# A change to a kernel

A Trainium2 kernel in raw Bass for eight cores. Each change is traced through the code before it is run; then its result is given, and at the end why.

## The inputs

From the reference program:

~~~python
D_MODEL = 1024
BATCH = 4
SEQ = 4096
DEPTH = 1
PLE_DIM = 256
HEAD_DIM = 64
DILATED_CFG = ((128, 1), (512, 4), (2048, 16))
N_GROUPS = 3
HEADS_PER_GROUP = 8
ATT_HEADS = N_GROUPS * HEADS_PER_GROUP
ATT_QKV = ATT_HEADS * HEAD_DIM
ATT_OUT = HEADS_PER_GROUP * HEAD_DIM
ROT_DIM = HEAD_DIM // 4
ROPE_THETA = 500000.0
GLA_HEADS = 4
GLA_DK = 128
GLA_DV = 256
GLA_KEY = GLA_HEADS * GLA_DK
GLA_VAL = GLA_HEADS * GLA_DV
GLA_GATE_RANK = 16
GLA_TAU = 16.0
GLA_CHUNK = 64
EPS = 1e-6
IN_SPLITS = (ATT_QKV, ATT_QKV, ATT_QKV, ATT_OUT,
             GLA_KEY, GLA_KEY, GLA_VAL, GLA_GATE_RANK, GLA_VAL,
             D_MODEL, D_MODEL)
IN_COLS = sum(IN_SPLITS)
def setup_inputs(seed: int = 0) -> dict:
    key = jax.random.key(seed)
    ks = jax.random.split(key, 18)
    f32 = jnp.float32
    def nrm(k, shape, fan_in):
        return jax.random.normal(k, shape, f32) * (fan_in ** -0.5)
    def gain(k, shape):
        return 1.0 + 0.1 * jax.random.normal(k, shape, f32)
    return {
        "x": jax.random.normal(ks[0], (BATCH, SEQ, D_MODEL), f32),
        "p": jax.random.normal(ks[1], (DEPTH, BATCH, SEQ, PLE_DIM), f32),
        "positions": jnp.broadcast_to(jnp.arange(SEQ, dtype=jnp.int32), (BATCH, SEQ)),
        "norm_g": gain(ks[2], (DEPTH, D_MODEL)),
        "w_in": nrm(ks[3], (DEPTH, D_MODEL, IN_COLS), D_MODEL),
        "qk_norm_q": gain(ks[4], (DEPTH, HEAD_DIM)),
        "qk_norm_k": gain(ks[5], (DEPTH, HEAD_DIM)),
        "gla_gate_w2": nrm(ks[6], (DEPTH, GLA_GATE_RANK, GLA_KEY), GLA_GATE_RANK),
        "gla_gate_b": 0.1 * jax.random.normal(ks[7], (DEPTH, GLA_KEY), f32),
        "gla_norm_g": gain(ks[8], (DEPTH, GLA_DV)),
        "w_att_proj": nrm(ks[9], (DEPTH, ATT_OUT, D_MODEL), ATT_OUT),
        "w_gla_proj": nrm(ks[10], (DEPTH, GLA_VAL, D_MODEL), GLA_VAL),
        "w_out": nrm(ks[11], (DEPTH, D_MODEL, D_MODEL), D_MODEL),
        "ple_norm_g": gain(ks[12], (DEPTH, D_MODEL)),
        "w_ple_gate": nrm(ks[13], (DEPTH, D_MODEL, D_MODEL), D_MODEL),
        "w_ple": nrm(ks[14], (DEPTH, PLE_DIM, D_MODEL), PLE_DIM),
    }
~~~

## The kernel

This version passes the check below. Parts that the changes do not touch are left out, as marked.

~~~python
import numpy as np
import ml_dtypes
import concourse.bass as bass
import concourse.mybir as mybir
from concourse.bass_utils import run_bass_kernel_spmd
F32 = mybir.dt.float32
BF16 = mybir.dt.bfloat16
I32 = mybir.dt.int32
AF = mybir.ActivationFunctionType
ALU = mybir.AluOpType
AX = mybir.AxisListType
NPBF = ml_dtypes.bfloat16
# ... lines 13 to 16 left out
C_QA, C_KA, C_VA, C_ZA, C_QG, C_KG, C_VG, C_GLR, C_ZG, C_GA, C_GB = (
# ... lines 18 to 57 left out
        groups.append(lst)
    return groups, NB
GRP, NB = _schedule()
ALLB = [b for g in GRP for b in g]
NTILE = ALLB[-1].qt + 1
OWN_THROUGH = [sum(1 for b in ALLB[:i + 1] if not b.halo) for i in range(NB)]
FREED_BY = {}
for _b in ALLB:
    FREED_BY[_b.kt] = ("k_free", _b.n + 1)
    FREED_BY[_b.vt] = ("v_free", _b.n + 1)
    if not _b.halo:
        FREED_BY[_b.qt] = ("q_free", _b.m + 1)
TILE_DONE = [FREED_BY[_t] for _b in ALLB for _t in ([_b.kt] if _b.halo else [_b.kt, _b.qt])]
GROUP_START = [0, len(GRP[0]), len(GRP[0]) + len(GRP[1]), NB]
def iterations():
    for i in range(NB + 4):
        a = ALLB[i] if i < NB else None
        b = ALLB[i - 2] if 0 <= i - 2 < NB else None
        c = ALLB[i - 3] if 0 <= i - 3 < NB and not ALLB[i - 3].halo else None
        e = ALLB[i - 4] if i - 4 >= GROUP_START[2] and not ALLB[i - 4].halo else None
        yield i, a, b, c, e
def group_columns(g):
    if g < 2:
        gi = GROUPS[g + 1][1]
# ... lines 82 to 88 stand in the diff
X_USES = [sum(1 for p in range(t + 1) if x_slot(p) == x_slot(t)) for t in range(32)]
class Memory:
    def __init__(self, nc):
        self.nc = nc
        self.count = 0
        self.dram(nc)
        self.sbuf()
        self.banks = [nc.alloc_psum_tensor("bank%d" % i, [128, 512], F32).ap() for i in range(8)]
        self.bankb = [b.bitcast(BF16) for b in self.banks]
    def dram(self, nc):
        def din(name, shape, dt):
            return nc.dram_tensor(name, list(shape), dt, kind="ExternalInput").ap()
        self.xs = din("xs", [4096, D], F32)
        self.posb = din("posb", [128, NB], I32)
        self.invf = din("invf", [128, 8], F32)
        self.pT_d = din("pT", [256, T], F32)
        self.cbf_d = din("cbf", [128, 13 * 128], BF16)
        self.trif_d = din("trif", [128, 128], F32)
        self.ng_d = din("ng", [128, D], F32)
        self.png_d = din("png", [128, D], F32)
        self.gq_d = din("gqb", [128, 64], F32)
        self.gk_d = din("gkb", [128, 64], F32)
        self.gqk_d = din("gqk", [128, 2], F32)
        self.gn_d = din("gnb", [128, 256], F32)
# ... lines 113 to 132 left out
    def ring(self, name, n, shape, dt):
        return [self.alloc(name, shape, dt) for _ in range(n)]
    def sbuf(self):
        self.top = 16512
        self.cbf = self.alloc("cbf", [128, 13 * 128], BF16)
        self.ident = self.cbf[:, 0:128]
        self.tri = self.cbf[:, 4 * 128:5 * 128]
        self.mask4 = self.cbf[:, 5 * 128:9 * 128]
        self.mask4h = self.cbf[:, 9 * 128:13 * 128]
        dead = self.top
        self.trif = self.alloc("trif", [128, 128], F32)
        self.gqb = self.alloc("gqb", [128, 64], F32)
        self.gkb = self.alloc("gkb", [128, 64], F32)
        self.gnb = self.alloc("gnb", [128, 256], F32)
# ... lines 147 to 150 left out
        self.gqk = self.alloc("gqk", [128, 2], F32)
# ... lines 152 to 190 left out
    def sbuf_gla(self, tables, base):
        first = self.wbuf[0].rearrange("p c n -> p (c n)")
        second = self.wbuf[1].rearrange("p c n -> p (c n)")
        self.Wkg = second[:, 0:4096].rearrange("p (c n) -> p c n", c=8)
        self.Wqg = second[:, 4096:8192].rearrange("p (c n) -> p c n", c=8)
        self.ktT = [second[:, 8192 + k * 512:8192 + (k + 1) * 512] for k in range(8)]
        self.Wvg = self.uaT.rearrange("p c t -> p (c t)").rearrange("p (c n) -> p c n", c=8)
        self.top = tables
        self.xg = [first[:, k * 1024:(k + 1) * 1024] for k in range(12)] + self.ring("xg", 4, [128, D], BF16)
# ... lines 200 to 204 left out
        self.ek = self.ring("ek", 2, [128, 512], F32)
        self.glr = self.alloc("glr", [128, 512], BF16)
        self.w2s = self.alloc("w2s", [128, 512], BF16)
        self.ktk4 = self.ring("ktk", 2, [128, 4, 4, 128], BF16)
# ... lines 209 to 211 left out
        qt = self.alloc("qtT", [128, 8, 4, 128], BF16)
        self.qtT = [qt[:, k] for k in range(8)]
        self.xn = [qt[:, 2 * k:2 * k + 2].rearrange("p a i t -> p (a i t)") for k in (2, 3)]
# ... lines 215 to 220 left out
        self.dec = self.alloc("dec", [128, 4, 16], F32)
        self.ss1 = self.alloc("ssx", [128, 32], F32)
        self.nr = self.ring("nr", 5, [128, 4], F32)
        self.ss3 = self.alloc("ss", [128, 4], F32)
        self.Sb = [late[:, k] for k in range(2)]
        self.vg = [vg[:, k] for k in range(2)]
        self.ubb = [ubb[:, k] for k in range(2)]
        self.GT = [am[:, k] for k in range(2)]
        self.am = [g.rearrange("p (h t) -> p h t", t=128) for g in self.GT]
        self.ktk = [self.ktk4[k // 4][:, k % 4] for k in range(8)]
        flats = [x.rearrange("p a b -> p (a b)") for x in (late, ubb, vg)] + [self.ktk4[1].rearrange("p i h t -> p (i h t)")]
        self.kd4 = [x.rearrange("p (i f) -> p i f", f=512) for x in flats]
        self.kd = [[k[:, i] for i in range(4)] for k in self.kd4]
        self.xt += [ubst.rearrange("p a c t -> p (a c t)").bitcast(F32), self.U.rearrange("p h e -> p (h e)")]
        self.top = self.xbase + 24576
        self.posi = self.alloc("posi", [128, NB], I32)
        self.posf = self.alloc("posf", [128, NB], F32)
        self.invt = self.alloc("invt", [128, 8], F32)
        self.ang = self.alloc("ang", [128, NB, 8], F32)
        self.angr = self.ring("angr", 2, [128, NB, 8], F32)
        self.kf = self.alloc("kf", [128, NB, 8], F32)
        self.sinT = self.alloc("sinT", [128, NB, 8], F32)
        self.cosT = self.alloc("cosT", [128, NB, 8], F32)
        assert self.top <= self.xbase + 24576 + 16384
    def xn_of(self, t):
        if t < 16:
            return self.xg[X_ORDER[t]]
        return self.xn[t % 2] if t < 26 else self.xg[12 + t % 4]
    def hT_of(self, t):
        j = X_ORDER[t]
        return (self.hTh if j < 16 else self.hTo)[:, :, (j % 16) * 128:(j % 16 + 1) * 128]
    def sbuf_merge(self, base, limit):
        self.Wzg = self.wbuf[1][:, :, 0:1024]
        self.Wza = self.wbuf[1][:, :, 1024:1536]
        self.ubT = self.hTh.rearrange("p c t -> p (c t)").rearrange("p (j c t) -> p j c t", c=8, t=128)
        self.top = base
        self.wfc = self.ring("wfc", 3, [128, 28, 128], BF16)
        self.sg = self.ring("sg", 2, [128, 512], F32)
        self.y1 = self.ring("yb", 2, [128, 512], F32)
        self.merge_top = self.top
        assert self.top <= limit
        self.top = limit
        self.sz = self.ring("sz", 2, [128, 512], F32)
        self.top = limit
        self.yT = self.alloc("yT", [128, 8, T], BF16)
        self.Wo = self.alloc("Wo", [128, 8, 1024], BF16)
        self.Wpg = self.alloc("Wpg", [128, 8, 1024], BF16)
        self.Wpl = self.alloc("Wpl", [128, 2, 1024], BF16)
        self.pTb.append(self.alloc("pTb", [128, T], BF16))
    def ubtok(self, c, tg):
        return self.ubT[:, 4 * tg:4 * tg + 4, c, :]
    def sbuf_final(self, base, limit):
        first = self.hTo.rearrange("p c t -> p (c t)").bitcast(F32)
        second = self.hTh.rearrange("p c t -> p (c t)").bitcast(F32)
        self.x1 = [(first if J < 8 else second)[:, (J % 8) * 1024:(J % 8 + 1) * 1024] for J in range(NT)]
        third = self.uaT.rearrange("p c t -> p (c t)")
        self.top = base
        fourth = self.alloc("xnT", [128, 8192], BF16)
        self.xnT = [(third if J < 8 else fourth)[:, (J % 8) * 1024:(J % 8 + 1) * 1024].rearrange("p (c t) -> p c t", t=128)
                    for J in range(NT)]
        self.o5 = self.ring("of", 2, [128, D], F32)
        self.xn5 = self.ring("xm", 2, [128, D], BF16)
        assert self.top <= self.merge_top
        self.top = self.merge_top
        self.xt5 = self.ring("xr", 3, [128, D], F32)
        self.pngb = self.alloc("pngb", [128, D], F32)
        self.junk5 = self.alloc("junk", [128, D], BF16)
        self.ss5 = self.alloc("ss", [128, NT], F32)
        self.sg5 = self.xt5[0:2]
        assert self.top <= limit, (self.top, limit)
    def hsrc(self, L0, n, step, c):
# ... lines 292 to 305 stand in the diff
    "xr_in0", "xr_in1", "xr_in2", "o_mm", "x1", "f_sq", "f_root", "f_rec", "xm",
    "xnT_in0", "xnT_in1", "ple_mm", "pg_mm", "sg5", "sg5m", "of", "out_st0", "out_st1",
)
def sp_program(nc, m, s):
    sp_gla(nc, m, s)
    sp_attention(nc, m, s)
    sp_final(nc, m, s)
def sp_gla(nc, m, s):
    sp = nc.sync
    def x_load(t):
        j = X_ORDER[t]
        if X_BEFORE[t] is not None:
            sp.wait_ge(s["xn"], X_BEFORE[t] + 1)
        sp.dma_start(out=m.xt[x_slot(t)], in_=m.xs[j * 128:(j + 1) * 128, :]).then_inc(s["x_in%d" % x_slot(t)], 16)
    def x_columns(t):
        sp.wait_ge(s["xn"], t + 1)
        if t >= 18:
            sp.wait_ge(s["hT_in%d" % (t % 2)], 16 * ((t - 16) // 2))
        sp.dma_start_transpose(out=m.hT_of(t), in_=m.xn_of(t)).then_inc(s["hT_in%d" % (t % 2)], 16)
# ... lines 325 to 338 stand in the diff
        for n in range(32):
            if X_BEFORE[n] == t:
                x_load(n)
    x_load(0)
    sp.dma_start(out=m.ident, in_=m.cbf_d[:, 0:128]).then_inc(s["cbf_in"], 16)
    sp.dma_start(out=m.ngb, in_=m.ng_d).then_inc(s["ngb_in"], 16)
    x_load(1)
    x_load(2)
    for dst, src in ((m.w2rep, m.w2_d), (m.parts, m.parts_d), (m.gbT, m.gb_d)):
        sp.dma_start(out=dst, in_=src).then_inc(s["w2_in"], 16)
    x_load(3)
# ... lines 350 to 362 stand in the diff
    sp.wait_ge(s["q_ps"], 16)
    sp.dma_start(out=m.posi, in_=m.posb).then_inc(s["pos_in"], 16)
    sp.dma_start(out=m.invt, in_=m.invf).then_inc(s["pos_in"], 16)
def sp_attention(nc, m, s):
    sp = nc.sync
    last = GRP[2][0]
    def key_columns(b):
        sp.wait_ge(s["rot"], b.n + 1)
        if b.n >= 5 and OWN_THROUGH[b.n - 4]:
            sp.wait_ge(s["scores"], 2 * OWN_THROUGH[b.n - 4])
        nw = 1 if b.halo else 2
        sp.dma_start_transpose(out=m.kqT[b.n % 5][:, 0:4 * nw, :],
                               in_=m.kqn[b.n % 3][:, 0:nw].rearrange("p w h e -> p (w h e)")).then_inc(
            s["kq_in%d" % (b.n % 3)], 16)
    def out_columns(e):
        sp.wait_ge(s["uab"], 2 * e.J + 2)
        sp.dma_start_transpose(out=m.uaT[:, :, e.J * 128:(e.J + 1) * 128],
                               in_=m.uab[e.J % 2].rearrange("p h e -> p (h e)")).then_inc(s["ua_in%d" % (e.J % 2)], 16)
    def other_groups(J):
        if J == 0:
            for k in range(3):
                sp.wait_ge(s["st_out%d" % k], 16 * len(range(k, 32, 3)))
        if J >= 3:
            sp.wait_ge(s["pv"], 4 * (32 + J - 3) + 4)
# ... lines 387 to 390 left out
        sp.dma_start_transpose(out=m.ubT[:, J], in_=m.scru[J * 128:(J + 1) * 128, :]).then_inc(s["u_in%d" % (J // 4)], 16)
# ... lines 392 to 416 left out
    sp = nc.sync
    sp.wait_ge(s["z_ps"], 48)
    sp.dma_start(out=m.pngb, in_=m.png_d).then_inc(s["png_in"], 16)
    def normed_columns(J):
        sp.wait_ge(s["xm"], J + 1)
        sp.dma_start_transpose(out=m.xnT[J], in_=m.xn5[J % 2]).then_inc(s["xnT_in%d" % (J % 2)], 16)
# ... lines 423 to 425 left out
        sp.dma_start(out=m.xt5[J % 3], in_=m.xs[T + J * 128:T + (J + 1) * 128, :]).then_inc(s["xr_in%d" % (J % 3)], 16)
# ... lines 427 to 436 left out
def hT_wait(eng, s, n):
    eng.wait_ge(s["hT"], min(n, 16))
    if n > 16:
        eng.wait_ge(s["hT_in0"], 16 * ((n - 15) // 2))
        eng.wait_ge(s["hT_in1"], 16 * ((n - 16) // 2))
# ... lines 442 to 450 left out
def pe_attention(nc, m, s):
    pe = nc.tensor
    def scores(b, st):
# ... lines 454 to 463 left out
        pe.matmul(xb, lhsT=m.ident, rhs=msk, start=True, stop=False, skip_group_check=True)
        pe.matmul(yb, lhsT=m.ident, rhs=msk, start=True, stop=False, skip_group_check=True)
# ... lines 466 to 475 left out
    def others(b, st):
# ... lines 477 to 483 left out
        pe.matmul(out, lhsT=m.ident, rhs=m.nat4[J % 3][:, st, :], start=True, stop=False, skip_group_check=True)
        pe.matmul(out, lhsT=m.ident, rhs=m.nat16[J % 3][:, st, :], start=False, stop=False, skip_group_check=True)
# ... lines 486 to 502 left out
    for i, a, b, c, e in iterations():
        if i == 3:
            pe.wait_ge(s["mask_in"], 16)
            pe.wait_ge(s["v_one"], 7)
            pe.wait_ge(s["am"], 16)
        if i in GROUP_START[1:3]:
            pe.wait_ge(s["w2_in%d" % (GROUP_START.index(i) - 1)], 96)
# ... lines 510 to 528 left out
        if NB <= i < NB + 3:
            if i == NB:
                pe.wait_ge(s["w2_in2"], 96)
# ... lines 532 to 536 left out
def unit_tokens(m, u):
    src, b = (m.hTh, 3 - u // 4) if u < 16 else (m.hTo, (u - 16) // 4)
    return [src[:, c, b * 512:(b + 1) * 512] for c in range(8)]
def unit_tile(u):
    return (u // 4) % 2 * 4 + u % 4
def pe_gla(nc, m, s):
    pe = nc.tensor
    pe.wait_ge(s["cbf_in"], 16)
    def x_transposes(t):
        pe.wait_ge(s["xn"], t + 1)
        if t >= 2:
            pe.wait_ge(s["hT"], t - 1)
        pv = m.bankb[6 + t % 2].rearrange("p (c t) -> p c t", t=128)
        for c in range(8):
            x = pe.transpose(out=pv[:, c, :], in_=m.xn_of(t)[:, c * 128:(c + 1) * 128], identity=m.ident)
        x.then_inc(s["x_tr"], 1)
    def gate_rows(g, bank):
        if g == 5:
            pe.wait_ge(s["hT"], 16)
        elif g >= 6:
            pe.wait_ge(s["glrd"], g)
        hT_wait(pe, s, min(4 * g + 4, 32))
        hs = unit_tokens(m, 4 * g)
        for c in range(8):
            mm = pe.matmul(bank, lhsT=m.Wglr[:, c, :], rhs=hs[c], start=(c == 0), stop=(c == 7))
        mm.then_inc(s["glr_ps"], 1)
    def logits(u):
        h = u % 4
        pe.wait_ge(s["glrc"], u // 4 + 1)
        if u >= 1:
            pe.wait_ge(s["ef"], u)
        if u >= 21:
            pe.wait_ge(s["qtT"], u - 16)
        pe.matmul(m.banks[0], lhsT=m.w2s[:, h * 128:(h + 1) * 128], rhs=m.glr, start=True, stop=True).then_inc(
            s["lgt_ps"], 1)
    def k_proj(u):
        h = u % 4
        bank = m.banks[(1, 3)[u % 2] if u < 16 else 1]
        if u >= 17:
# ... lines 576 to 582 stand in the diff
            mm = pe.matmul(bank, lhsT=m.Wkg[:, c, h * 128:(h + 1) * 128], rhs=hs[c], start=(c == 0), stop=(c == 7))
        mm.then_inc(s["k_ps"], 1)
    def q_proj(u):
        h = u % 4
        bank = m.banks[3 if u < 20 else 0]
        if 17 <= u < 20:
            pe.wait_ge(s["qtT"], u - 16)
        if u == 16:
            pe.wait_ge(s["ktT"], 16)
            pe.wait_ge(s["wq_in"], 32)
        if u >= 20:
            pe.wait_ge(s["ef"], u + 1)
        hs = unit_tokens(m, u)
# ... lines 596 to 605 stand in the diff
        for k in range(16):
            it, i = 3 - k // 4, k % 4
            mm = pe.matmul(m.banks[6 + c % 2], lhsT=m.xg[k][:, c * 128:(c + 1) * 128], rhs=m.kd[it][i],
                           start=(k == 0), stop=(k == 15))
        mm.then_inc(s["gt_ps"], 1)
    def halo_state(c):
        pe.wait_ge(s["gt"], c + 1)
        if c == 0:
            pe.wait_ge(s["wv_in"], 64)
            pe.wait_ge(s["glrd"], 5)
        for h in range(4):
            mm = pe.matmul(m.banks[4 + h // 2][:, (h % 2) * 256:(h % 2 + 1) * 256], lhsT=m.GT[c % 2][:, h * 128:(h + 1) * 128],
                           rhs=m.Wvg[:, c, h * 256:(h + 1) * 256], start=(c == 0 and h % 2 == 0), stop=(c == 7),
                           skip_group_check=True)
        mm.then_inc(s["s_ps"], 1)
    def values(j):
        for half in range(2):
            if j == 0:
                pe.wait_ge(s["u0"] if half else s["qtT"], 2 if half else 4)
                pe.wait_ge(s["sb0"], 2)
            else:
                pe.wait_ge(s["U"], 4 * (j - 1) + 2 * half + 2)
            for c in range(8):
                mm = pe.matmul(m.banks[3 + half], lhsT=m.hTo[:, c, j * 128:(j + 1) * 128],
                               rhs=m.Wvg[:, c, half * 512:(half + 1) * 512], start=(c == 0), stop=(c == 7))
            mm.then_inc(s["v_ps"], 1)
    def inner(j):
        n, i = j // 4, j % 4
        pe.wait_ge(s["qtT"], 4 * n + 4)
        pe.wait_ge(s["ktT"], 16 + 4 * n + 4)
        if j == 0:
            pe.wait_ge(s["sb0"], 2)
        else:
            pe.wait_ge(s["am"], j)
        for h in range(4):
            u = 16 + 4 * n + h
            mm = pe.matmul(m.banks[5][:, h * 128:(h + 1) * 128], lhsT=m.ktT[unit_tile(u)][:, i * 128:(i + 1) * 128],
                           rhs=m.qtT[unit_tile(u)][:, i, :], start=True, stop=True)
        mm.then_inc(s["att_ps"], 1)
    def state_sum(j):
# ... lines 646 to 652 stand in the diff
                h = 2 * hp + hh
                mm = pe.matmul(m.banks[3 + hp][:, hh * 256:(hh + 1) * 256], lhsT=m.ktk[4 * (n % 2) + i][:, h, :],
                               rhs=m.vg[j % 2][:, h * 256:(h + 1) * 256], start=True, stop=True)
            mm.then_inc(s["kv_ps"], 1)
    def outputs(j):
        n, i = j // 4, j % 4
        pe.wait_ge(s["am"], j + 1)
        pe.wait_ge(s["vg"], 2 * j + 2)
        for hp in range(2):
            if j == 0:
                pe.wait_ge(s["gt"], 8)
            else:
                pe.wait_ge(s["ubb"], 4 * (j - 1) + 2 * hp + 2)
            for hh in range(2):
                h = 2 * hp + hh
                u = 16 + 4 * n + h
                reg = m.banks[6 + hp][:, hh * 256:(hh + 1) * 256]
                if j >= 1:
                    pe.wait_ge(s["Sb"], 4 * (j - 1) + h + 1)
                pe.matmul(reg, lhsT=m.qtT[unit_tile(u)][:, i, :], rhs=m.Sb[(j + 1) % 2][:, h * 256:(h + 1) * 256],
                          start=True, stop=False)
                mm = pe.matmul(reg, lhsT=m.am[j % 2][:, h, :], rhs=m.vg[j % 2][:, h * 256:(h + 1) * 256],
                               start=False, stop=True)
            mm.then_inc(s["o_ps"], 1)
    for t in X_STEPS[0]:
        x_transposes(t)
    pe.wait_ge(s["wglr"], 1)
    gate_rows(0, m.banks[4])
    k_proj(0)
    pe.wait_ge(s["w2part"], 7)
    logits(0)
    for u in range(16):
        if u >= 1:
            k_proj(u)
        logits(u + 1)
        if u % 4 == 2:
# ... lines 689 to 694 stand in the diff
    for x in range(4):
        u = 16 + x
        if x >= 1:
# ... lines 698 to 703 stand in the diff
            k_proj(u)
            halo_state(2 * x - 1)
        halo_rows(2 * x + 1)
        if x >= 1:
            q_proj(u)
        halo_state(2 * x)
    halo_state(7)
    gate_rows(5, m.banks[2])
    for j in range(16):
        u = 20 + j
        values(j)
        inner(j)
        if j < 12:
            logits(u)
            k_proj(u)
        if j == 12:
            pe.wait_ge(s["w1_in"], 96)
            pe.wait_ge(s["qtT"], 16)
            pe.wait_ge(s["ef"], 32)
            attn_project(nc, m, s, ALLB[0], ALLB[0].kt, 512, "k_mm")
        if j == 14:
            pe.wait_ge(s["ktT"], 32)
            attn_project(nc, m, s, ALLB[0], ALLB[0].vt, 1024, "v_mm")
# ... lines 727 to 830 left out
def act_turns(nc, m, s, lo, hi):
# ... lines 832 to 839 left out
    for i, a, b, c, e in iterations():
        if not lo <= i < hi:
            continue
        if i == 0:
            act.wait_ge(s["kv_ps"], 30)
            act.wait_ge(s["qtT"], 16)
# ... lines 846 to 865 left out
            if a.n >= 7 and OWN_THROUGH[a.n - 6]:
                act.wait_ge(s["pv"], 4 * OWN_THROUGH[a.n - 6])
            act.activation(out=m.V[a.n % 7][:, :, 0:64], in_=m.banks[a.vt % 4].rearrange("p (h e) -> p h e", e=64),
                           func=AF.Copy).then_inc(s["v_free"], 1)
        if c is not None and c.d != 1:
            act.wait_ge(s["pv"], 4 * c.m + 4)
            if c.m >= 3:
                act.wait_ge(s["st_out%d" % (c.m % 3)], 16 * (c.m // 3))
            act.activation(out=m.ost[c.m % 3][:, 1, :], in_=m.banks[7][:, 0:260], func=AF.Copy).then_inc(s["pvB_out"], 1)
        if a is not None and not a.halo:
            act.wait_ge(s["q_mm"], a.m + 1)
            act.wait_ge(s["ssq"], a.n + a.m)
            act.activation(out=m.sqs[(a.n + a.m + 1) % 2], in_=m.banks[a.qt % 4], func=AF.Square, scale=0.125).then_inc(
                s["sqq"], 1)
def act_exp(nc, m, s, c, st):
    act = nc.scalar
    act.wait_ge(s["scores"], 2 * c.m + st + 1)
    for which in range(2):
        e = 4 * c.m + 2 * st + which
        if e >= 4:
            act.wait_ge(s["pv"], e - 3)
        act.activation(out=m.PT[e % 4], in_=m.banks[4 + which], func=AF.Exp, scale=0.125).then_inc(s["ex"], 1)
def act_gla(nc, m, s):
    act = nc.scalar
    def stats(t):
        col = m.ss1[:, t:t + 1]
        act.wait_ge(s["x_in%d" % x_slot(t)], 16 * X_USES[t])
        if 18 <= t < 26:
            act.wait_ge(s["hT_in%d" % (t % 2)], 16 * ((t - 16) // 2))
        if t >= 30:
            act.wait_ge(s["hT_in%d" % (t % 2)], 16 * ((t - 18) // 2))
        act.activation(out=m.xn_of(t), in_=m.xt[x_slot(t)], func=AF.Square, accum_out=col).then_inc(s["x_sq"], 1)
        act.wait_ge(s["x_sq"], t + 1)
        act.activation(out=col, in_=col, func=AF.Ln, scale=1.0 / D, bias=EPS).then_inc(s["x_ln"], 1)
        act.wait_ge(s["x_ln"], t + 1)
        act.activation(out=col, in_=col, func=AF.Exp, scale=-0.5).then_inc(s["x_rs"], 1)
    def sines():
        for k, dst in enumerate((m.sinT, m.cosT)):
            act.wait_ge(s["angle"], k + 1)
            act.activation(out=dst, in_=m.angr[k], func=AF.Sin).then_inc(s["table"], 1)
    def gate_rows(g, bank):
        act.wait_ge(s["glr_ps"], g + 1)
        act.wait_ge(s["lgt_ps"], 4 * g)
        act.activation(out=m.glr, in_=bank, func=AF.Copy).then_inc(s["glr"], 1)
    def gate(u):
        ef = m.ef[u % 2]
        act.wait_ge(s["lgt_ps"], u + 1)
        if u >= 2:
            act.wait_ge(s["ek"], u - 1)
        if u >= 18:
            act.wait_ge(s["qtT"], u - 17)
            act.wait_ge(s["dec"], u - 17)
        if u == 0:
            act.wait_ge(s["negb"], 1)
        act.activation(out=ef, in_=m.banks[0], func=AF.Exp, scale=-1.0, bias=m.negb[:, u % 4:u % 4 + 1]).then_inc(s["ef"], 1)
        act.wait_ge(s["ef"], u + 1)
        act.activation(out=ef, in_=ef, func=AF.Ln, bias=1.0).then_inc(s["sp"], 1)
    def decays(u):
        ef, h = m.ef[u % 2], u % 4
        act.wait_ge(s["cum"], u + 1)
        if u >= 2:
            act.wait_ge(s["ktT"], u - 1)
        if u < 16:
            act.wait_ge(s["nr"], u + 1)
            act.activation(out=m.ek[u % 2], in_=ef, func=AF.Exp, scale=1.0 / 16, bias=m.nr[u // 4 + 1][:, h:h + 1]).then_inc(
                s["ek"], 1)
            return
        act.activation(out=m.ek[u % 2], in_=ef, func=AF.Exp, scale=1.0 / 16).then_inc(s["ek"], 1)
        act.wait_ge(s["ek"], u + 1)
        n = (u - 16) // 4
        act.activation(out=m.dec[:, h, 4 * n:4 * n + 4], in_=ef[:, 127:512:128], func=AF.Exp, scale=-1.0 / 16).then_inc(
            s["dec"], 1)
        act.wait_ge(s["dec"], u - 15)
        act.activation(out=ef, in_=ef, func=AF.Exp, scale=-1.0 / 16).then_inc(s["eq"], 1)
    def halo_rows(c):
        act.wait_ge(s["gt_ps"], c + 1)
        if c >= 2:
            act.wait_ge(s["s_ps"], c - 1)
        act.activation(out=m.GT[c % 2], in_=m.banks[6 + c % 2], func=AF.Copy).then_inc(s["gt"], 1)
# ... lines 945 to 973 left out
    for u in range(16):
# ... lines 975 to 978 left out
        for t in X_STEPS[2 + u]:
            stats(t)
    for x in range(4):
# ... lines 982 to 987 left out
        for t in X_STEPS[18 + x]:
            stats(t)
    for half in range(2):
        act.wait_ge(s["s_ps"], 8)
        act.wait_ge(s["u0"], half + 1)
        act.activation(out=m.Sb[1][:, half * 512:(half + 1) * 512], in_=m.banks[4 + half], func=AF.Copy).then_inc(s["sb0"], 1)
    gate_rows(5, m.banks[2])
    for j in range(16):
# ... lines 996 to 1002 left out
        for t in X_STEPS[22 + j]:
# ... lines 1004 to 1057 left out
def dve_positions(nc, m, s):
    v = nc.vector
    v.wait_ge(s["pos_in"], 32)
# ... lines 1061 to 1082 left out
def dve_tables(nc, m, s):
    v = nc.vector
    v.tensor_tensor(out=m.gprod, in0=m.gqk[:, 0:1], in1=m.gqk[:, 1:2], op=ALU.mult).then_inc(s["gprod"], 1)
    v.wait_ge(s["table"], 2)
    for w, gain in enumerate((m.gkb, m.gqb)):
# ... lines 1088 to 1097 left out
def dve_turns(nc, m, s, lo, hi):
# ... lines 1099 to 1148 left out
    for i, a, b, c, e in iterations():
        if not lo <= i < hi:
            continue
        if i == 0:
# ... lines 1153 to 1155 left out
            v.wait_ge(s["eq"], 16)
# ... lines 1157 to 1184 left out
def dve_gla(nc, m, s):
    v = nc.vector
    v.memset(m.rmask, 1.0).then_inc(s["g_zero"], 1)
    v.memset(m.nr[0], 0.0).then_inc(s["g_zero"], 1)
    v.wait_ge(s["g_zero"], 2)
    v.memset(m.rmask[:, 0:512:128], 0.0).then_inc(s["g_zero"], 1)
    def weight_parts():
        high = m.ek[0].bitcast(BF16)[:, 0:512]
        mid = m.ek[1].bitcast(BF16)[:, 0:512]
        v.wait_ge(s["w2_in"], 48)
# ... lines 1195 to 1218 left out
        v.wait_ge(s["glrb"], g + 1)
        v.tensor_tensor(out=m.glr[96:128, :], in0=rest[96:128, :], in1=m.glr[96:128, :], op=ALU.subtract).then_inc(
            s["glrc"], 1)
    def normalise(t):
        v.wait_ge(s["x_rs"], t + 1)
        v.scalar_tensor_tensor(out=m.xn_of(t), in0=m.xt[x_slot(t)], scalar=m.ss1[:, t:t + 1], in1=m.ngb, op0=ALU.mult,
                               op1=ALU.mult).then_inc(s["xn"], 1)
    def rows(t):
        v.wait_ge(s["x_tr"], t + 1)
        v.tensor_copy(out=m.hT_of(t), in_=m.bankb[6 + t % 2].rearrange("p (c t) -> p c t", t=128)).then_inc(s["hT"], 1)
    def sums(u):
        ef, h = m.ef[u % 2], u % 4
        v.wait_ge(s["sp"], u + 1)
        if u < 16:
            v.tensor_tensor_scan(out=ef, data0=ef, data1=ef, initial=0.0, op0=ALU.add, op1=ALU.max).then_inc(s["cum"], 1)
            v.wait_ge(s["cum"], u + 1)
            if u >= 4:
                v.wait_ge(s["nr"], u - 3)
            v.scalar_tensor_tensor(out=m.nr[u // 4 + 1][:, h:h + 1], in0=ef[:, 511:512], scalar=-1.0 / 16,
                                   in1=m.nr[u // 4][:, h:h + 1], op0=ALU.mult, op1=ALU.add).then_inc(s["nr"], 1)
        else:
            v.tensor_tensor_scan(out=ef, data0=m.rmask, data1=ef, initial=0.0, op0=ALU.mult, op1=ALU.add).then_inc(s["cum"], 1)
    def keys(u):
# ... lines 1242 to 1249 stand in the diff
    def queries(u):
        bank = m.banks[3 if u < 20 else 0]
        v.wait_ge(s["q_ps"], u - 15)
        v.wait_ge(s["eq"], u - 15)
        if u >= 24:
            v.wait_ge(s["o_ps"], 2 * (4 * ((u - 24) // 4) + 4))
        if u == 20:
            v.wait_ge(s["hT_in0"], 80)
            v.wait_ge(s["hT_in1"], 80)
# ... lines 1259 to 1264 stand in the diff
            v.wait_ge(s["o_ps"], 2 * (j - 1))
        v.tensor_tensor(out=m.am[j % 2], in0=m.banks[5].rearrange("p (h t) -> p h t", t=128),
                        in1=m.trif.unsqueeze(1).to_broadcast([128, 4, 128]), op=ALU.mult).then_inc(s["am"], 1)
    def states(j):
        for h in range(4):
            if h % 2 == 0:
                v.wait_ge(s["kv_ps"], 2 * j + h // 2 + 1)
            kv = m.banks[3 + h // 2][:, (h % 2) * 256:(h % 2 + 1) * 256]
            if j == 0:
                v.wait_ge(s["u0"], 2)
                v.tensor_tensor(out=m.U[:, h, :], in0=m.U[:, h, :], in1=kv, op=ALU.add).then_inc(s["U"], 1)
            else:
                v.wait_ge(s["U"], 4 * (j - 1) + h + 1)
                if j <= 15:
                    v.wait_ge(s["Sb"], 4 * (j - 1) + h + 1)
                v.scalar_tensor_tensor(out=m.U[:, h, :], in0=m.U[:, h, :], scalar=m.dec[:, h, j - 1:j], in1=kv,
                                       op0=ALU.mult, op1=ALU.add).then_inc(s["U"], 1)
    def out_norm(j):
        v.wait_ge(s["ors"], j + 1)
        if j >= 2:
            v.wait_ge(s["u_st%d" % (j % 2)], 16 * (j // 2))
        for h in range(4):
            v.scalar_tensor_tensor(out=m.ubb[j % 2][:, h * 256:(h + 1) * 256],
                                   in0=m.banks[6 + h // 2][:, (h % 2) * 256:(h % 2 + 1) * 256],
                                   scalar=m.ss3[:, h:h + 1], in1=m.gnb, op0=ALU.mult, op1=ALU.mult).then_inc(s["ubb"], 1)
    v.wait_ge(s["ngb_in"], 16)
    normalise(0)
    normalise(1)
    rows(0)
    normalise(2)
    rows(1)
    v.wait_ge(s["wgl_in"], 16)
    v.tensor_copy(out=m.Wglr.rearrange("p c (r n) -> p c r n", n=16),
                  in_=m.Wgl.unsqueeze(2).to_broadcast([128, 8, 8, 16])).then_inc(s["wglr"], 1)
    normalise(3)
    rows(2)
    rows(3)
    weight_parts()
    v.wait_ge(s["g_zero"], 3)
    gate_parts(0, m.banks[4])
    sums(0)
    normalise(4)
    normalise(5)
    for u in range(16):
        keys(u)
# ... lines 1310 to 1315 stand in the diff
        for t in X_STEPS[2 + u]:
            normalise(t)
    for x in range(4):
        u = 16 + x
        if x >= 1:
# ... lines 1321 to 1326 stand in the diff
        for t in X_STEPS[18 + x]:
            normalise(t)
    for half in range(2):
        v.wait_ge(s["s_ps"], 8)
        v.tensor_copy(out=m.U[:, 2 * half:2 * half + 2, :], in_=m.banks[4 + half].rearrange("p (h e) -> p h e", e=256)).then_inc(
            s["u0"], 1)
    v.wait_ge(s["const_b"], 80)
    for j in range(16):
        u = 20 + j
        if j >= 1:
            out_norm(j - 1)
        band(j)
        if j < 12 and j % 4 == 0:
            gate_parts(5 + j // 4, m.banks[2])
        if j < 12:
            sums(u)
            keys(u)
        if j < 15:
            states(j)
        if j < 12:
            queries(u)
        for t in X_STEPS[22 + j]:
            normalise(t)
        if j == 15:
# ... lines 1351 to 1359 left out
def dve_z(nc, m, s):
# ... lines 1361 to 1363 left out
    for k, (tg, which, fc) in enumerate(Z_TILES):
# ... lines 1365 to 1367 left out
        if which == "g":
            dst = m.ubtok(fc, tg)
            v.tensor_tensor(out=dst, in0=dst, in1=m.sz[k % 2].rearrange("p (k t) -> p k t", t=128), op=ALU.mult).then_inc(
                s["z_out"], 1)
        else:
            dst = m.uaT[:, fc, tg * 512:(tg + 1) * 512]
            v.tensor_tensor(out=dst, in0=dst, in1=m.sz[k % 2], op=ALU.mult).then_inc(s["z_out"], 1)
# ... lines 1375 to 1411 left out
                            op=ALU.add).then_inc(s["x1"], 1)
        if J >= 1:
            normed(J - 1)
    v.wait_ge(s["x1"], 32)
    normed(15)
    for J in range(NT):
        for half in range(2):
            hc = slice(half * 512, (half + 1) * 512)
            sg = m.sg5[J % 2][:, hc]
            v.wait_ge(s["sg5"], 2 * J + half + 1)
            v.wait_ge(s["ple_mm"], 2 * J + half + 1)
            v.tensor_tensor(out=sg, in0=m.banks[4 * (1 - J % 2) + half], in1=sg, op=ALU.mult).then_inc(s["sg5m"], 1)
            v.wait_ge(s["sg5m"], 2 * J + half + 1)
            if J >= 2:
                v.wait_ge(s["out_st%d" % (J % 2)], 16 * (J // 2))
            v.tensor_tensor(out=m.o5[J % 2][:, hc], in0=sg, in1=m.x1[J][:, hc], op=ALU.add).then_inc(s["of"], 1)
def pool_program(nc, m, s):
    pool_gla(nc, m, s)
    pool_attention(nc, m, s)
    pool_merge(nc, m, s)
    pool_out(nc, m, s)
def columns(m, c0, c1, col, width):
    return m.w_in[c0 * 128:c1 * 128, col:col + width].rearrange("(c p) n -> p c n", p=128)
def pool_gla(nc, m, s):
# ... lines 1436 to 1444 stand in the diff
    for k in range(4):
        pool.wait_ge(s["k_ps"], 2 * k + 5)
        c, col = 4 * (k % 2), 512 * (k // 2)
        pool.dma_start(out=m.Wvg[:, c:c + 4, col:col + 512], in_=columns(m, c, c + 4, C_VG + col, 512)).then_inc(s["wv_in"], 16)
    def out_store(j):
        pool.wait_ge(s["ubb"], 4 * j + 4)
        pool.dma_start(out=m.scru[j * 128:(j + 1) * 128, :], in_=m.ubb[j % 2]).then_inc(s["u_st%d" % (j % 2)], 16)
    def states(j):
        for h in range(4):
            pool.wait_ge(s["U"], 4 * j + h + 1)
            pool.wait_ge(s["dec"], 4 * (j // 4) + h + 1)
            if j >= 1:
                pool.wait_ge(s["o_ps"], 2 * (j - 1) + h // 2 + 1)
            pool.tensor_scalar(out=m.Sb[j % 2][:, h * 256:(h + 1) * 256], in0=m.U[:, h, :], scalar1=m.dec[:, h, j:j + 1],
                               scalar2=None, op0=ALU.mult).then_inc(s["Sb"], 1)
    pool.wait_ge(s["gt_ps"], 8)
    for j in range(16):
        if j < 6:
            pool.wait_ge(s["v_ps"], 2 * j + 2)
            o, col = ((512, C_KA + 1024), (1024, C_VA + 1024), (0, C_QA + 1024))[j // 2]
            c = 4 * (j % 2)
            pool.dma_start(out=m.wbuf[0][:, c:c + 4, o:o + 512], in_=columns(m, c, c + 4, col, 512)).then_inc(s["w1_in"], 16)
        if j >= 1:
            out_store(j - 1)
# ... lines 1469 to 1473 left out
def pool_attention(nc, m, s):
# ... lines 1475 to 1477 left out
    for g in range(3):
# ... lines 1479 to 1482 left out
        for p in range(6):
# ... lines 1484 to 1486 left out
            pool.dma_start(out=m.wbuf[(g + 1) % 2][:, c:c + 4, o:o + 512], in_=columns(m, c, c + 4, col, 512)).then_inc(
                s["w2_in%d" % g], 16)
def pool_merge(nc, m, s):
# ... lines 1490 to 1497 left out
    for fc in range(8):
        if fc >= 3:
            pool.wait_ge(s["y_ps"], 8 * (fc - 2))
        for (nch, off), src in zip(FC_PART, srcs):
            pool.dma_start(out=m.wfc[fc % 3][:, off:off + nch, :],
                           in_=src[:, fc * 128:(fc + 1) * 128].rearrange("(c p) n -> p c n", p=128)).then_inc(
# ... lines 1504 to 1509 left out
        if fc >= 2:
            for dst, src in bigs[2 * fc - 4:2 * fc - 2]:
                pool.dma_start(out=dst, in_=src.rearrange("(c p) n -> p c n", p=128)).then_inc(s["big_in"], 16)
# ... lines 1513 to 1536 left out
def _host_consts(hf):
    p = np.arange(128)
    kp, qp = p[:, None], p[None, :]
    ident = np.eye(128, dtype=np.float32)
# ... lines 1541 to 1544 left out
    cbf = np.concatenate([ident, m_prev, m_cur, m_halo, tri, m_prev, m_cur, m_prev, m_cur,
                          m_halo, m_cur, m_halo, m_cur], axis=1).astype(NPBF)
    return cbf, tri
# ... lines 1548 to 1550 left out
def _prep_inputs(x, p, positions, norm_g, w_in, qk_norm_q, qk_norm_k, gla_gate_w2, gla_gate_b,
# ... lines 1552 to 1561 left out
    shared = {
# ... lines 1563 to 1565 left out
        "gqb": np.ascontiguousarray(np.broadcast_to(qk_norm_q[0][None, :], (128, 64))),
        "gkb": np.ascontiguousarray(np.broadcast_to(qk_norm_k[0][None, :], (128, 64))),
        "gqk": np.ascontiguousarray(np.stack([_other_gain(qk_norm_q[0]), _other_gain(qk_norm_k[0])], axis=1)),
        "gnb": np.ascontiguousarray(np.broadcast_to(gla_norm_g[0][None, :], (128, 256))),
# ... lines 1570 to 1575 left out
    for core in range(8):
        b, hf = core // 2, core % 2
        cbf, tri = _host_consts(hf)
# ... lines 1579 to 1592 left out
        m.update({"xs": xs, "posb": posb, "pT": np.ascontiguousarray(p[0, b, hf * T:(hf + 1) * T, :].T),
                  "cbf": cbf, "trif": tri})
# ... lines 1595 to 1607 left out
~~~

## The check

Each version is built for the chip and then run in the instruction-level simulator with its race detector on. The run must end, and the outputs must be finite and agree with the reference within bounds. A version can fail by a data race, a semaphore race, a deadlock, NaN or inf, wrong values, a read of memory that it has not written, or a refusal by the build. The simulator fills memory that was never written with NaN and refuses most reads of bytes that still belong to an earlier tile.

## Change 1, to the kernel above

~~~diff
--- before.py
+++ after.py
@@ -82,7 +82,7 @@
         return ((0, C_QA + gi * 512), (512, C_KA + gi * 512), (1024, C_VA + gi * 512))
     return ((0, C_ZG), (512, C_ZG + 512), (1024, C_ZA))
 X_ORDER = [j for b in (3, 2, 1, 0) for j in range(4 * b, 4 * b + 4)] + list(range(16, 32))
-X_STEPS = [[0, 1, 2, 3], [4, 5], [6, 7]] + [[t] for t in range(8, 32)] + [[] for _ in range(12)]
+X_STEPS = [[0, 1, 2, 3], [4, 5], [6, 7]] + [[t] for t in range(8, 20)] + [[], []] + [[t] for t in range(20, 32)] + [[] for _ in range(10)]
 def x_slot(t):
     return t % 4 if t < 27 else t % 3
 X_BEFORE = [max([p for p in range(t) if x_slot(p) == x_slot(t)], default=None) for t in range(32)]
@@ -292,14 +292,14 @@
         src, s = (self.hTh, L0) if L0 < T else (self.hTo, L0 - T)
         return src[:, c, s:s + (n - 1) * step + 1:step]
 SIGNALS = (
-    "cbf_in", "mask_in", "ngb_in", "w2_in", "const_b", "pos_in", "x_in0", "x_in1", "x_in2", "x_in3", "wgl_in", "wk_in0", "wk_in1", "wk_in2", "wk_in3", "wq_in", "wv_in", "w1_in", "w2_in0", "w2_in1", "w2_in2",
+    "cbf_in", "mask_in", "ngb_in", "w2_in", "const_b", "pos_in", "x_in0", "x_in1", "x_in2", "x_in3", "wgl_in", "wk_in0", "wk_in1", "wq_in", "wv_in", "w1_in", "w2_in0", "w2_in1", "w2_in2",
     "x_sq", "x_ln", "x_rs", "xn", "x_tr", "hT", "hT_in0", "hT_in1",
     "posf", "ang", "angstep", "angle", "table",
     "v_one", "k_mm", "v_mm", "q_mm", "k_free", "v_free", "q_free", "sqk", "sqq", "ssq", "lnv", "rs", "rt1", "rt2",
     "gtab", "rot", "kq_in0", "kq_in1", "kq_in2", "qT", "scores", "ex", "pv", "pvA_out", "pvB_out", "rl", "uab", "ua_in0", "ua_in1", "gprod",
     "st_out0", "st_out1", "st_out2", "nat_in0", "nat_in1", "nat_in2",
     "u_st0", "u_st1", "u_in0", "u_in1", "u_in2", "u_in3", "g_zero", "w2part", "negb", "wglr", "glr_ps", "glr", "glrd", "glrb", "glrc", "lgt_ps", "ef",
-    "sp", "cum", "nr", "ek", "eq", "dec", "k_ps", "q_ps", "ktT", "qtT", "kd_in0", "kd_in1", "kd_in2", "kd_in3", "gt_ps", "gt", "s_ps", "u0", "sb0",
+    "sp", "cum", "nr", "ek", "eq", "dec", "k_ps", "q_ps", "ktT", "qtT", "kt_ps", "ktk", "kd_in0", "kd_in1", "kd_in2", "kd_in3", "gt_ps", "gt", "s_ps", "u0", "sb0",
     "U", "Sb", "v_ps", "vg", "att_ps", "am", "kv_ps", "o_ps", "osq", "oln", "ors", "ubb",
     "z_ps", "sz", "z_out",
     "m_in0", "m_in1", "m_in2", "big_in", "png_in", "y_ps", "sg", "y1", "y2", "yT",
@@ -325,14 +325,13 @@
     def key_rows(u):
         h = u % 4
         sp.wait_ge(s["ktT"], u + 1)
-        if u >= 4:
-            sp.wait_ge(s["kd_in%d" % h], 16 * (u // 4))
+        if u >= 20:
+            sp.wait_ge(s["kd_in%d" % h], 16 * ((u - 16) // 4))
         if u == 20:
             sp.wait_ge(s["gt_ps"], 8)
         if u >= 24:
             sp.wait_ge(s["kv_ps"], 8 * ((u - 24) // 4) + 8)
-        dst = m.kd4[u // 4][:, :, h * 128:(h + 1) * 128] if u < 16 else m.ktk4[(u // 4) % 2][:, :, h, :]
-        sp.dma_start_transpose(out=dst, in_=m.ktT[unit_tile(u)]).then_inc(s["kd_in%d" % h], 16)
+        sp.dma_start_transpose(out=m.ktk4[(u // 4) % 2][:, :, h, :], in_=m.ktT[unit_tile(u)]).then_inc(s["kd_in%d" % h], 16)
     def x_next(t):
         if t >= 16:
             x_columns(t)
@@ -350,13 +349,15 @@
     sp.wait_ge(s["wk_in0"], 16)
     for t in range(4):
         x_next(t)
-    for dst, src in ((m.trif, m.trif_d), (m.gqb, m.gq_d), (m.gkb, m.gk_d), (m.gqk, m.gqk_d), (m.gnb, m.gn_d)):
-        sp.dma_start(out=dst, in_=src).then_inc(s["const_b"], 16)
-    sp.dma_start(out=m.cbf[:, 128:13 * 128], in_=m.cbf_d[:, 128:13 * 128]).then_inc(s["mask_in"], 16)
     for t in X_STEPS[1]:
         x_next(t)
     for u in range(32):
-        key_rows(u)
+        if u == 16:
+            for dst, src in ((m.trif, m.trif_d), (m.gqb, m.gq_d), (m.gkb, m.gk_d), (m.gqk, m.gqk_d), (m.gnb, m.gn_d)):
+                sp.dma_start(out=dst, in_=src).then_inc(s["const_b"], 16)
+            sp.dma_start(out=m.cbf[:, 128:13 * 128], in_=m.cbf_d[:, 128:13 * 128]).then_inc(s["mask_in"], 16)
+        if u >= 16:
+            key_rows(u)
         for t in X_STEPS[2 + u]:
             x_next(t)
     sp.wait_ge(s["k_ps"], 32)
@@ -576,7 +577,7 @@
             pe.wait_ge(s["ktT"], u)
         elif u >= 2:
             pe.wait_ge(s["ktT"], u - 1)
-        if u < 4:
+        if u < 2:
             pe.wait_ge(s["wk_in%d" % u], 16)
         hs = unit_tokens(m, u)
         for c in range(8):
@@ -596,10 +597,18 @@
         for c in range(8):
             mm = pe.matmul(bank, lhsT=m.Wqg[:, c, h * 128:(h + 1) * 128], rhs=hs[c], start=(c == 0), stop=(c == 7))
         mm.then_inc(s["q_ps"], 1)
+    def k_transposes(u):
+        tv = m.bankb[(2, 5)[u % 2]][:, 0:512].rearrange("p (i t) -> p i t", t=128)
+        pe.wait_ge(s["ktT"], u + 1)
+        if u >= 2:
+            pe.wait_ge(s["ktk"], u - 1)
+        src = m.ktT[unit_tile(u)]
+        for i in range(4):
+            t = pe.transpose(out=tv[:, i, :], in_=src[:, i * 128:(i + 1) * 128], identity=m.ident)
+        t.then_inc(s["kt_ps"], 1)
     def halo_rows(c):
         if c == 0:
-            for h in range(4):
-                pe.wait_ge(s["kd_in%d" % h], 64)
+            pe.wait_ge(s["ktk"], 16)
             pe.wait_ge(s["hT"], 16)
         if c >= 2:
             pe.wait_ge(s["gt"], c - 1)
@@ -646,7 +655,7 @@
         n, i = j // 4, j % 4
         if i == 0:
             for h in range(4):
-                pe.wait_ge(s["kd_in%d" % h], 16 * (n + 5))
+                pe.wait_ge(s["kd_in%d" % h], 16 * (n + 1))
         for hp in range(2):
             pe.wait_ge(s["vg"], 2 * j + hp + 1)
             for hh in range(2):
@@ -689,6 +698,8 @@
             if u >= 6:
                 pe.wait_ge(s["glrd"], u // 4 + 1)
             gate_rows(u // 4 + 1, m.banks[4])
+        if u >= 1:
+            k_transposes(u - 1)
         for t in X_STEPS[1 + u]:
             if t < 16:
                 x_transposes(t)
@@ -698,6 +709,7 @@
             logits(u)
         if x == 0:
             k_proj(u)
+            k_transposes(15)
             q_proj(u)
         halo_rows(2 * x)
         if x >= 1:
@@ -1242,8 +1254,10 @@
         bank = m.banks[(1, 3)[u % 2] if u < 16 else 1]
         v.wait_ge(s["k_ps"], u + 1)
         v.wait_ge(s["ek"], u + 1)
-        if u >= 8:
-            v.wait_ge(s["kd_in%d" % (u % 4)], 16 * ((u - 8) // 4 + 1))
+        if 8 <= u < 24:
+            v.wait_ge(s["kt_ps"], u - 7)
+        if u >= 24:
+            v.wait_ge(s["kd_in%d" % (u % 4)], 16 * ((u - 24) // 4 + 1))
         if u >= 24:
             v.wait_ge(s["att_ps"], 4 * ((u - 24) // 4) + 4)
         v.tensor_tensor(out=m.ktT[unit_tile(u)], in0=bank, in1=m.ek[u % 2], op=ALU.mult).then_inc(s["ktT"], 1)
@@ -1259,6 +1273,11 @@
         v.scalar_tensor_tensor(out=m.qtT[unit_tile(u)], in0=bank.rearrange("p (i t) -> p i t", t=128), scalar=128.0 ** -0.5,
                                in1=m.ef[u % 2].rearrange("p (i t) -> p i t", t=128), op0=ALU.mult, op1=ALU.mult).then_inc(
             s["qtT"], 1)
+    def key_rows(u):
+        h = u % 4
+        tv = m.bankb[(2, 5)[u % 2]][:, 0:512].rearrange("p (i t) -> p i t", t=128)
+        v.wait_ge(s["kt_ps"], u + 1)
+        v.tensor_copy(out=m.kd4[u // 4][:, :, h * 128:(h + 1) * 128], in_=tv).then_inc(s["ktk"], 1)
     def band(j):
         v.wait_ge(s["att_ps"], j + 1)
         if j >= 2:
@@ -1310,6 +1329,8 @@
         sums(u + 1)
         if u % 4 == 2:
             gate_parts(u // 4 + 1, m.banks[4])
+        if u >= 1:
+            key_rows(u - 1)
         for t in X_STEPS[1 + u]:
             if t < 16:
                 rows(t)
@@ -1321,6 +1342,7 @@
             sums(u)
         if x == 0:
             keys(u)
+            key_rows(15)
         if x >= 1:
             keys(u)
         queries(u)
@@ -1436,9 +1458,8 @@
     pool = nc.gpsimd
     pool.dma_start(out=m.Wgl, in_=columns(m, 0, 8, C_GLR, 16)).then_inc(s["wgl_in"], 16)
     pool.wait_ge(s["x_in1"], 16)
-    for h in range(4):
-        pool.dma_start(out=m.Wkg[:, :, h * 128:(h + 1) * 128], in_=columns(m, 0, 8, C_KG + h * 128, 128)).then_inc(
-            s["wk_in%d" % h], 16)
+    pool.dma_start(out=m.Wkg[:, :, 0:128], in_=columns(m, 0, 8, C_KG, 128)).then_inc(s["wk_in0"], 16)
+    pool.dma_start(out=m.Wkg[:, :, 128:512], in_=columns(m, 0, 8, C_KG + 128, 384)).then_inc(s["wk_in1"], 16)
     for k in range(2):
         pool.wait_ge(s["k_ps"], 2 * k + 1)
         pool.dma_start(out=m.Wqg[:, 4 * k:4 * k + 4, :], in_=columns(m, 4 * k, 4 * k + 4, C_QG, 512)).then_inc(s["wq_in"], 16)
~~~

### Trace

1. Inventory, in the diff's order.
 - `X_STEPS`: x tiles 20..31 move two entries later.
 - `SIGNALS`: `wk_in2`, `wk_in3` leave; `kt_ps`, `ktk` enter.
 - SP `key_rows`: now only u >= 16, always into `ktk4`; its `kd_in` thresholds are re-based.
 - SP loop: const and mask loads move to u == 16.
 - PE `k_proj`: `wk_in` wait for u < 2.
 - PE `k_transposes`: new, banks 2 and 5; `halo_rows(0)` waits `ktk` 16; `state_sum` waits `kd_in` 16*(n+1).
 - DVE `keys`: `kt_ps` wait for 8 <= u < 24, `kd_in` from 24.
 - DVE `key_rows`: new, PSUM to `kd4`.
 - Pool: two Wkg loads instead of four.

2. `X_STEPS` indices. Entries 0, 1, 2 hold tiles 0-3, 4-5, 6-7. `range(8, 20)` gives 12 entries, 3..14. Entries 15 and 16 are empty. `range(20, 32)` fills 17..28, so entry k holds tile k+3. Ten empties fill 29..38. The length is 39, as before (3+24+12). The largest printed index is 22+15 = 37, so nothing goes out of range. Before, entry k held tile k+5 from entry 3 on. Tile 25 therefore moves from entry 20 to entry 22.

3. Halo transposes of x. PE and DVE `rows` use `X_STEPS[1 + u]` for `t < 16`; tile 15 is at entry 10 (u = 9), unchanged. These are unaffected.

4. New PE transposes. `k_transposes(u)` waits `ktT` u+1, so `keys(u)` has written the tile. Output is bf16, 512 elements (1024 bytes of a 2 KiB bank) with unit step and even runs; the Trainium skill's PSUM page says each element then lands at its own address. Could bank 2 be overwritten while DVE reads it? `k_transposes(2)` waits `ktk >= 1`, which `key_rows(0)` raises; u=15 waits 14, reached by `key_rows(13)`, the last user of bank 5. Closed.

5. Other users of banks 2 and 5. `halo_state` writes banks 4 and 5, but only after `gt`, which follows `gt_ps`, whose first matmul follows `pe.wait_ge(s["ktk"], 16)`. `gate_rows(5, m.banks[2])` comes later on PE still. The order holds.

6. `ktT` reuse. `keys(8)` rewrites tile 0 and waits `kt_ps` 1 (transpose of u=0). `keys(23)` waits 16. `keys(24)` waits `kd_in0` 16, the DMA of u=16, the first increment there. `keys(31)` waits `kd_in3` 32, the DMA of u=23. These counts agree with SP `key_rows` being limited to u >= 16. `state_sum` at n=0 waits 16 and at n=3 waits 64, four DMAs per head. Good.

7. Does the new exchange stall in the halo loop? PE at trip u issues `k_proj(u)`, `logits(u+1)`, then `k_transposes(u-1)`, needing `ktT` u, from `keys(u-1)` in DVE's previous trip. DVE at trip u runs `keys(u)`, `sums(u+1)`, then `key_rows(u-1)`, needing `kt_ps` u. At u=8 `keys(8)` needs `kt_ps` 1, issued in PE trip 1. At x=0 PE runs `k_proj(16)` then `k_transposes(15)`; DVE runs `keys(16)` (`kt_ps` 9) then `key_rows(15)`. No cycle among these printed lines.

8. Weights and constants. `wk_in1` covers columns 128..511, so heads 1..3 are covered; u=2 and u=3 follow u=1 on PE. `trif` and `gnb` are read after `v.wait_ge(s["const_b"], 80)`, and SP issues five loads at u == 16; that point needs only SP's earlier trips. PE waits `mask_in` 16 at i == 3. Shapes of `key_rows`: `kd4` slice and `tv` are both [128, 4, 128], a DVE PSUM read and SBUF write, which is legal.

9. Now tiles 16..31 under the new timetable. `xn_of(t)` for 16 <= t < 26 is `m.xn[t % 2]`, carved from `qt` tiles 4..7. Those are the tiles `queries(20)`..`queries(23)` write, since `unit_tile(20)` = 4. This is guarded in `queries`:
 `if u == 20: v.wait_ge(s["hT_in0"], 80)` and `v.wait_ge(s["hT_in1"], 80)`.
 Increments come from `x_columns(t)`, 16 each, by parity. `hT_in0`: 16, 18, 20, 22, 24 make 80. `hT_in1`: 17, 19, 21, 23, 25 make 80; without tile 25 it stands at 64.

10. Where does DVE normalise tile 25? The halo loop uses `X_STEPS[2 + u]`, entries 2..17, ending with tile 20. The x loop uses `X_STEPS[18 + x]`, entries 18..21, tiles 21..24. The j loop uses `X_STEPS[22 + j]`, so entry 22, tile 25, falls at j=0.

11. Order inside DVE's trip j=0: `band(0)`, `gate_parts(5, ...)`, `sums(20)`, `keys(20)`, `states(0)`, then `queries(20)`, and only then `for t in X_STEPS[22 + j]: normalise(t)`, i.e. `normalise(25)`. So `queries(20)` waits for `hT_in1` 80 before `normalise(25)` is issued on the same queue.

12. Could SP supply the increment anyway? `x_columns(25)` opens with `sp.wait_ge(s["xn"], t + 1)`, that is 26. `xn` is raised only by `normalise`, once per tile; after tiles 0..24 it is 25. SP reaches tile 25 at its trip u=20 and waits for 26. DVE waits for `hT_in1` 80, SP for `xn` 26, and each is held by the other. No other printed line raises `hT_in1` or `xn`. In the earlier timetable tile 25 was entry 20, x=2, ahead of `queries(20)`, which is why the same wait was satisfiable.

13. Is an earlier stop or race visible? ACT `stats(25)` also comes in trip j=0, in order, and cannot replace the DVE increment. The left-out ACT lines cannot break the cycle, because it lies between DVE and SP. The remaining places (banks, `kd4`, `ktT`, constants) showed correct guards. Whether another engine touches the `kd4` bytes during the halo units depends partly on lines left out.

14. Ranking. The DVE/SP cycle at j=0 is certain on every schedule: `queries(20)` needs the transpose of tile 25, whose normalisation stands behind it on DVE. No race or wrong operand was found earlier. The forecast is a hang.

Verdict before the run: it deadlocks (chance of passing: 3 in 100).

### Result

The version deadlocked.

~~~text
DeadlockException: Deadlock detected!
simulate(): machine quiescent with 5 timeline(s) still parked — deadlock:
  Core 0: SP waits for DVE, DVE waits for SP.
  Core 0: SP is stuck at I-272 (EventSemaphore, just before kernel.py:324): s_xn (Sem122) is 25 and must be >= 26. DVE I-12381 (TensorScalarPtr, kernel.py:1236) would add 1, but comes 3 instructions after I-12378, where DVE is stuck; 6 more instructions would add to it.
  Core 0: DVE is stuck at I-12378 (EventSemaphore, just before kernel.py:1273): s_hT_in1 (Sem126) is 64 and must be >= 80. SP I-274 (DmaTransposeAnt, kernel.py:324) would add 16, but comes 2 instructions after I-272, where SP is stuck; 3 more instructions would add to it.
  Core 0: ACT is stuck at I-9213 (EventSemaphore, just after kernel.py:963): s_lgt_ps (Sem183) is 21 and must be >= 22. PE I-1676 (Matmult, kernel.py:571) would add 1, but comes 1 instruction after I-1675, where PE is stuck; 10 more instructions would add to it.
  Core 0: PE is stuck at I-1675 (EventSemaphore, just before kernel.py:571): s_qtT (Sem194) is 4 and must be >= 5. DVE I-12379 (TensorScalarPtr, kernel.py:1273) would add 1, but comes 1 instruction after I-12378, where DVE is stuck; 11 more instructions would add to it.
  Core 0: PL is stuck at I-15602 (EventSemaphore, just before kernel.py:1472): s_ubb (Sem217) is 0 and must be >= 4. DVE I-12383 (TensorScalarPtr, kernel.py:1306) would add 1, but comes 5 instructions after I-12378, where DVE is stuck; 63 more instructions would add to it.
~~~

## Trying a fix

Steps 9 to 12 found this fault. DVE, stuck before kernel.py:1273, needs s_hT_in1 80 but sees 64; SP, stuck before kernel.py:324, needs s_xn 26 but sees 25. A repair must place tile 25 by entry 21, ahead of `queries(20)`; one empty entry does that.

~~~diff
--- before.py
+++ after.py
@@ -83,5 +83,5 @@
     return ((0, C_ZG), (512, C_ZG + 512), (1024, C_ZA))
 X_ORDER = [j for b in (3, 2, 1, 0) for j in range(4 * b, 4 * b + 4)] + list(range(16, 32))
-X_STEPS = [[0, 1, 2, 3], [4, 5], [6, 7]] + [[t] for t in range(8, 20)] + [[], []] + [[t] for t in range(20, 32)] + [[] for _ in range(10)]
+X_STEPS = [[0, 1, 2, 3], [4, 5], [6, 7]] + [[t] for t in range(8, 20)] + [[]] + [[t] for t in range(20, 32)] + [[] for _ in range(11)]
 def x_slot(t):
     return t % 4 if t < 27 else t % 3
~~~

Tile 25 lands in entry 21: DVE issues `normalise(25)` at x=3, and SP transposes it in trip 19, after `key_rows(19)`, whose `ktT` 20 is also raised at x=3. `hT_in1` then reaches 80 before `queries(20)` needs it. The list keeps 39 entries. Tiles 26 to 31 still come one trip later than in the passing kernel, so left-out buffer users or row waits, and a race hidden behind the hang, are the remaining risk; the printed waits hold. Chance of passing: 85 in 100.

The patched version passed the check.

The run confirms the cure: the check passes, and the patched version was not run on a chip. `queries(20)` keeps its waits and no order is added. The patch gives up one of the two empty entries, so tiles 20 to 31 move one entry later, not two. "A repair must place tile 25 by entry 21" is too strong: `normalise(25)` ahead of `queries(20)` in trip j=0 would also break the cycle; that is untried.

## Why change 1 failed

The rule comes from the code: each queue meets its waits in program order, so every increment that a wait counts must be reachable without passing that wait. `queries(20)` to `queries(23)` write the `qt` bytes that `xn_of` lends to tiles 16 to 25. The waits for all four stand at `queries(20)` and count five transposes per parity. The old timetable had tile 25 at entry 20 (x=2), ahead of it. The two waits are real semaphore waits, so a chip would hang too (not run).

The trace in hindsight. The forecast of a hang was right, by the real cause. Steps 10 to 12 decided it, and they hold. Step 5 rests on the printed order of `halo_state` and `gate_rows`. Step 13 left other touches of the `kd4` bytes open because of left-out lines; the patched version passes with the PE transposes, `key_rows` and the `kd4` writes unchanged, so that doubt closes for the simulator.

To carry over. When work is moved later in a per-step timetable, recount for each wait with a fixed total whether the increments it needs are still issued ahead of it, following the producer's own wait back to the waiting engine's queue.
